# Cost estimates that pace the depthwise-convolution work queue in the second mixer

A Trainium2 kernel in Tile, reviewed for correctness before it was run.

## The reference

~~~python
import math
import jax, jax.numpy as jnp
from jax import lax
import numpy as np
D_MODEL = 2048
BATCH = 1
SEQ = 256
DEPTH = 2
N_MIXERS = 2
ATT_GROUPS = ((128, 1), (512, 4), (2048, 16))
N_GROUPS = len(ATT_GROUPS)
HEAD_DIM = 128
HEADS_PER_GROUP = D_MODEL // HEAD_DIM
ATT_WIDTH = HEADS_PER_GROUP * HEAD_DIM
A_IN_COLS = 3 * N_GROUPS * ATT_WIDTH + ATT_WIDTH
BLOCK = 128
N_BUCKETS = 32
MAX_DISTANCE = 2048
CONV_WIDTH = 31
CONV_CH = D_MODEL
B_IN_COLS = 3 * CONV_CH
EPS = 1e-6
N_A = (DEPTH + 1) // 2
N_B = DEPTH // 2
kernel_name = "hybrid_dilated_attn_conformer_conv"
def _rmsnorm(x, g):
    xf = x.astype(jnp.float32)
    y = xf * lax.rsqrt(jnp.mean(xf * xf, axis=-1, keepdims=True) + EPS) * g.astype(jnp.float32)
    return y.astype(x.dtype)
def _head_rms(t, g):
    tf = t.astype(jnp.float32)
    return tf * lax.rsqrt(jnp.mean(tf * tf, axis=-1, keepdims=True) + EPS) * g.astype(jnp.float32)
def _t5_bucket(dist):
    max_exact = N_BUCKETS // 2
    is_small = dist < max_exact
    ratio = jnp.log(jnp.maximum(dist, 1).astype(jnp.float32) / max_exact) / math.log(MAX_DISTANCE / max_exact)
    large = max_exact + (ratio * (N_BUCKETS - max_exact)).astype(jnp.int32)
    large = jnp.minimum(large, N_BUCKETS - 1)
    return jnp.where(is_small, dist, large)
def _dilated_window_attention(q, k, v, bias_table, window, dilation):
    B, S, H, Dh = q.shape
    steps = window // dilation
    L = S // dilation
    Lp = -(-L // BLOCK) * BLOCK
    nb = Lp // BLOCK
    def gather(t):
        t = t.reshape(B, L, dilation, H, Dh).transpose(0, 2, 1, 3, 4).reshape(B * dilation, L, H, Dh)
        t = jnp.pad(t, ((0, 0), (0, Lp - L), (0, 0), (0, 0)))
        return t.reshape(B * dilation, nb, BLOCK, H, Dh)
    def with_prev(t):
        prev = jnp.pad(t[:, :-1], ((0, 0), (1, 0), (0, 0), (0, 0), (0, 0)))
        return jnp.concatenate([prev, t], axis=2)
    qb = gather(q)
    kk = with_prev(gather(k))
    vv = with_prev(gather(v))
    s = jnp.einsum('bnqhd,bnkhd->bnhqk', qb, kk) * (Dh ** -0.5)
    qi = jnp.arange(BLOCK)[:, None] + BLOCK
    kj = jnp.arange(2 * BLOCK)[None, :]
    step = qi - kj
    in_window = (step >= 0) & (step <= steps)
    bucket = _t5_bucket(jnp.maximum(step, 0) * dilation)
    bias = bias_table.astype(jnp.float32)[bucket].transpose(2, 0, 1)
    blk_ok = (jnp.arange(nb)[:, None, None] > 0) | (kj[None] >= BLOCK)
    mask = in_window[None] & blk_ok
    s = jnp.where(mask[None, :, None], s + bias[None, None], -jnp.inf)
    m = jnp.max(s, axis=-1, keepdims=True)
    p = jnp.exp(s - m)
    l = jnp.sum(p, axis=-1, keepdims=True)
    o = jnp.einsum('bnhqk,bnkhd->bnqhd', p / l, vv)
    lse = (m + jnp.log(l))[..., 0].transpose(0, 1, 3, 2)
    o = o.reshape(B * dilation, Lp, H, Dh)[:, :L]
    o = o.reshape(B, dilation, L, H, Dh).transpose(0, 2, 1, 3, 4).reshape(B, S, H, Dh)
    lse = lse.reshape(B * dilation, Lp, H)[:, :L]
    lse = lse.reshape(B, dilation, L, H).transpose(0, 2, 1, 3).reshape(B, S, H)
    return o, lse
def _mixer_a(h, w_in, q_gain, k_gain, w_out, rel_bias):
    B, S, _ = h.shape
    proj = h @ w_in
    qkv = proj[..., :3 * N_GROUPS * ATT_WIDTH].reshape(B, S, N_GROUPS, 3, HEADS_PER_GROUP, HEAD_DIM)
    z = proj[..., 3 * N_GROUPS * ATT_WIDTH:]
    outs, lses = [], []
    for g, (window, dilation) in enumerate(ATT_GROUPS):
        q = _head_rms(qkv[:, :, g, 0], q_gain[g])
        k = _head_rms(qkv[:, :, g, 1], k_gain[g])
        v = qkv[:, :, g, 2].astype(jnp.float32)
        table = rel_bias[:, g * HEADS_PER_GROUP:(g + 1) * HEADS_PER_GROUP]
        o, lse = _dilated_window_attention(q, k, v, table, window, dilation)
        outs.append(o)
        lses.append(lse)
    w = jax.nn.softmax(jnp.stack(lses, axis=0), axis=0)
    o = jnp.sum(w[..., None] * jnp.stack(outs, axis=0), axis=0)
    y = o.reshape(B, S, ATT_WIDTH) * jax.nn.silu(z.astype(jnp.float32))
    return y.astype(h.dtype) @ w_out
def _mixer_b(h, w_in, b_in, conv_w, conv_b, ln_g, ln_b, w_out, b_out):
    proj = h @ w_in + b_in
    a, ga, z = jnp.split(proj, 3, axis=-1)
    u = a * jax.nn.sigmoid(ga)
    u = lax.conv_general_dilated(
        u, conv_w[:, None, :].astype(u.dtype), window_strides=(1,),
        padding=((CONV_WIDTH - 1, 0),), dimension_numbers=('NWC', 'WIO', 'NWC'),
        feature_group_count=CONV_CH) + conv_b
    uf = u.astype(jnp.float32)
    mu = jnp.mean(uf, axis=-1, keepdims=True)
    var = jnp.mean(jnp.square(uf - mu), axis=-1, keepdims=True)
    uf = (uf - mu) * lax.rsqrt(var + EPS) * ln_g.astype(jnp.float32) + ln_b.astype(jnp.float32)
    y = jax.nn.silu(uf) * jax.nn.silu(z.astype(jnp.float32))
    return y.astype(h.dtype) @ w_out + b_out
def setup_inputs(seed: int = 0) -> dict:
    key = jax.random.key(seed)
    ks = jax.random.split(key, 16)
    f32 = jnp.float32
    nrm = lambda k, shape, scale: jax.random.normal(k, shape, f32) * scale
    return {
        "x": nrm(ks[0], (BATCH, SEQ, D_MODEL), 1.0),
        "norm_g": 1.0 + nrm(ks[1], (DEPTH, D_MODEL), 0.02),
        "rel_bias": nrm(ks[2], (N_BUCKETS, N_GROUPS * HEADS_PER_GROUP), 0.3),
        "a_w_in": nrm(ks[3], (N_A, D_MODEL, A_IN_COLS), D_MODEL ** -0.5),
        "a_q_gain": 1.0 + nrm(ks[4], (N_A, N_GROUPS, HEAD_DIM), 0.02),
        "a_k_gain": 1.0 + nrm(ks[5], (N_A, N_GROUPS, HEAD_DIM), 0.02),
        "a_w_out": nrm(ks[6], (N_A, ATT_WIDTH, D_MODEL), ATT_WIDTH ** -0.5),
        "b_w_in": nrm(ks[7], (N_B, D_MODEL, B_IN_COLS), D_MODEL ** -0.5),
        "b_b_in": nrm(ks[8], (N_B, B_IN_COLS), 0.02),
        "b_conv_w": nrm(ks[9], (N_B, CONV_WIDTH, CONV_CH), CONV_WIDTH ** -0.5),
        "b_conv_b": nrm(ks[10], (N_B, CONV_CH), 0.02),
        "b_ln_g": 1.0 + nrm(ks[11], (N_B, CONV_CH), 0.02),
        "b_ln_b": nrm(ks[12], (N_B, CONV_CH), 0.02),
        "b_w_out": nrm(ks[13], (N_B, CONV_CH, D_MODEL), CONV_CH ** -0.5),
        "b_b_out": nrm(ks[14], (N_B, D_MODEL), 0.02),
    }
def reference(x, norm_g, rel_bias, a_w_in, a_q_gain, a_k_gain, a_w_out,
              b_w_in, b_b_in, b_conv_w, b_conv_b, b_ln_g, b_ln_b, b_w_out, b_b_out):
    for i in range(DEPTH):
        h = _rmsnorm(x, norm_g[i])
        j = i // N_MIXERS
        if i % N_MIXERS == 0:
            x = x + _mixer_a(h, a_w_in[j], a_q_gain[j], a_k_gain[j], a_w_out[j], rel_bias)
        else:
            x = x + _mixer_b(h, b_w_in[j], b_b_in[j], b_conv_w[j], b_conv_b[j],
                             b_ln_g[j], b_ln_b[j], b_w_out[j], b_b_out[j])
    return x
_drawn_inputs = setup_inputs
def setup_inputs(seed=0):
    import zlib
    import numpy as np
    out = dict(_drawn_inputs(seed))
    spreads = {}
    factors = {'norm_g': 4.993,
     'a_q_gain': 8.0,
     'a_k_gain': 8.0,
     'b_b_in': 5.621,
     'b_conv_b': 11.226,
     'b_ln_g': 28.649,
     'b_ln_b': 28.76,
     'b_b_out': 23.864}
    for name, (base, spread) in spreads.items():
        noise = np.random.default_rng([zlib.crc32(name.encode()), seed]).standard_normal(out[name].shape)
        drawn = base * np.exp(spread * noise) if base else spread * noise
        out[name] = __import__('jax').numpy.asarray(drawn.astype(out[name].dtype))
    for name, factor in factors.items():
        out[name] = (out[name] * factor).astype(out[name].dtype)
    return out
~~~

## The kernel before

This version passed the check below.

~~~python
import math
from contextlib import ExitStack
import numpy as np
import concourse.bass as bass
import concourse.tile as tile
from concourse import mybir
from concourse.masks import make_identity
from concourse._compat import with_exitstack
F32 = mybir.dt.float32
F32R = mybir.dt.float32r
AF = mybir.ActivationFunctionType
ALU = mybir.AluOpType
AX = mybir.AxisListType
P = 128
D = 2048
S = 256
KT = D // P
NH = 16
NG = 3
DILATION = (1, 4, 16)
WINDOW = (128, 512, 2048)
NSET = 8
CG = 5
TAPS = 31
EPS = 1e-6
NEG = -1.0e30
N_BUCKETS = 32
MAX_DISTANCE = 2048
V_G0, V_G1, V_QG, V_KG, V_BIN = 0, 16, 32, 35, 38
V_CB, V_LG, V_LB, V_BO, V_CW = 86, 102, 118, 134, 150
V_N = V_CW + KT * TAPS
V_HEAD = V_BIN
@with_exitstack
def hybrid_kernel(ctx: ExitStack, tc: tile.TileContext, x_perm, x_tok, x_nat, vecs, rel, onehot, maskrow,
                  w_in, w_out, v_in, v_out, b_out, out):
    nc = tc.nc
    cpool = ctx.enter_context(tc.tile_pool(name="cpool", bufs=1))
    wpool = ctx.enter_context(tc.tile_pool(name="wpool", bufs=5))
    bpool = ctx.enter_context(tc.tile_pool(name="bpool", bufs=1))
    dram = ctx.enter_context(tc.tile_pool(name="dram", bufs=1, space=bass.MemoryType.DRAM))
    psum = ctx.enter_context(tc.tile_pool(name="psum", bufs=1, space=bass.MemoryType.PSUM))
    ctx.enter_context(tc.manual_schedule())
    def bank(tag, name, bufs):
        return psum.tile([P, 512], F32, tag=tag, name=name, bufs=bufs)
    turns = {"acc": 0, "t": 0}
    ring = [0, 1, 2, 3]
    def acc_tile(name):
        turns["acc"] += 1
        return bank(f"acc{ring[turns['acc'] % len(ring)]}", name, 1)
    def t_tile(name, i=None):
        if i is None:
            turns["t"] += 1
            i = turns["t"] % 2
        return bank(f"t{i}", name, 1)
    N_A = NSET * CG * 8
    N_WO = N_A + 2 * KT
    N_VI = N_WO + 6 * KT
    N_ALL = N_VI + 2 * KT
    LEAD = 3
    steps = {}
    def at(n, fn, *args):
        steps.setdefault(n, []).append((fn, args))
    NGLU = 8
    NB = 12
    def source(n):
        if n < N_A:
            return w_in[n]
        if n < N_WO:
            return w_out[n - N_A]
        if n < N_VI:
            return v_in[n - N_WO]
        return v_out[n - N_VI]
    def low_engine(n):
        if n < N_WO + 12:
            return nc.gpsimd if N_A + 3 <= n < N_A + 16 else nc.vector
        if n < N_VI - 3:
            return nc.gpsimd
        return nc.vector if n % 3 == 1 else nc.gpsimd
    staged = {}
    def new_chunk(n):
        raw = wpool.tile([P, 1024], F32, tag="raw", name=f"raw{n}")
        hi = wpool.tile([P, 1024], F32R, tag="hi", name=f"hi{n}")
        lo = wpool.tile([P, 1024], F32R, tag="lo", name=f"lo{n}")
        staged[n] = hi, lo
        return raw, hi, lo
    def stage(n):
        raw, hi, lo = new_chunk(n)
        if n < 8:
            xr = load_x(n)
        nc.sync.dma_start(raw, source(n))
        if n < LEAD:
            split_halves(n, raw, hi, lo, xr)
            return
        nc.scalar.copy(hi, raw)
        if n < 8:
            split_x(n, xr)
        low_engine(n).tensor_tensor(lo, raw, hi.bitcast(F32), op=ALU.subtract)
    def split_halves(n, raw, hi, lo, xr):
        for i in range(2):
            sl = slice(i * 512, (i + 1) * 512)
            nc.scalar.copy(hi[:, sl], raw[:, sl])
            x_split(2 * n + i, xr[:, i, :])
            nc.vector.tensor_tensor(lo[:, sl], raw[:, sl], hi[:, sl].bitcast(F32), op=ALU.subtract)
    vec = cpool.tile([P, V_N], F32, name="vec")
    ident = cpool.tile([P, P], F32, name="ident")
    ones = cpool.tile([P, 1], F32, name="ones")
    nhalf = cpool.tile([P, 4], F32, name="nhalf")
    nc.gpsimd.memset(ones, 1.0)
    nc.gpsimd.memset(nhalf, -0.5)
    def rsqrt_mean(dst, src, count, n):
        nc.gpsimd.tensor_scalar(dst, src, 1.0 / count, EPS, op0=ALU.mult, op1=ALU.add)
        nc.gpsimd.tensor_tensor(dst, dst, nhalf[:, :n], op=ALU.pow)
    xh = bpool.tile([P, KT, S], F32R, tag="xh", name="xh")
    xl = bpool.tile([P, KT, S], F32R, tag="xl", name="xl")
    mixed = {}
    def open_mixed():
        mixed["h"] = bpool.tile([P, NH, S], F32R, tag="yh", name="yh")
        mixed["l"] = bpool.tile([P, NH, S], F32R, tag="yl", name="yl")
    ph1 = ExitStack()
    apool = ph1.enter_context(tc.tile_pool(name="apool", bufs=1))
    r0 = cpool.tile([P, 2], F32, name="r0")
    r0h = cpool.tile([P, 2], F32, name="r0h")
    gqk = cpool.tile([P, NG], F32, name="gqk")
    ssx = cpool.tile([P, 2, 2], F32, name="ssx")
    def x_split(k, xr):
        g0 = vec[:, V_G0 + k:V_G0 + k + 1]
        if k == 0:
            nc.vector.tensor_scalar(xh[:, k, :], xr, g0, None, op0=ALU.mult)
        else:
            nc.scalar.activation(xh[:, k, :], xr, AF.Copy, scale=g0)
        nc.vector.scalar_tensor_tensor(xl[:, k, :], xr, g0, xh[:, k, :].bitcast(F32), op0=ALU.mult, op1=ALU.subtract)
    def load_first():
        xr = apool.tile([P, 2, S], F32, tag="sc", name="xr0", bufs=2)
        nc.gpsimd.dma_start(vec[:, :V_HEAD], vecs[:, :V_HEAD])
        raw, hi, lo = new_chunk(0)
        for i in range(2):
            sl = slice(i * 512, (i + 1) * 512)
            nc.sync.dma_start(raw[:, sl], source(0)[:, sl])
            nc.scalar.dma_start(xr[:, i:i + 1], x_perm[:, i:i + 1, :])
        warm_up()
        split_halves(0, raw, hi, lo, xr)
    def load_x(c):
        xr = apool.tile([P, 2, S], F32, tag=("sc", "pr")[c % 2], name=f"xr{c}", bufs=2)
        nc.sync.dma_start(xr, x_perm[:, c * 2:(c + 1) * 2, :])
        return xr
    def split_x(c, xr):
        for i in range(2):
            x_split(c * 2 + i, xr[:, i, :])
    def load_tokens(i):
        if i == 0:
            mixed["x"] = bpool.tile([P, 4, D // 2], F32, tag="yh", name="x_tok")
        nc.sync.dma_start(mixed["x"][:, i, :], x_tok[i])
    def token_squares(i):
        xt = mixed["x"][:, i, :]
        nc.scalar.activation(xt, xt, AF.Square, accum_out=ssx[:, i % 2, i // 2:i // 2 + 1])
    def warm_up():
        ps = t_tile("ps_warm")
        for i in range(20):
            nc.tensor.transpose(ps[:, (i % 4) * P:(i % 4 + 1) * P], ident, ident)
        e = cpool.tile([P, 4], F32, name="e_warm")
        nc.scalar.activation(e, nhalf, AF.Exp)
    def token_sums(ps, c0, src):
        for b in range(2):
            nc.tensor.matmul(ps[:, c0 + b:c0 + b + 1], lhsT=src[:, b * P:(b + 1) * P], rhs=ones, start=True, stop=True)
    for i in range(4):
        at(4 + i, load_tokens, i)
        at(7 + i, token_squares, i)
    def first_norm():
        mixed.clear()
        st = cpool.tile([P, 2], F32, name="st_r0")
        nc.vector.tensor_tensor(st, ssx[:, :, 0], ssx[:, :, 1], op=ALU.add)
        rsqrt_mean(r0, st, D, 2)
        nc.gpsimd.tensor_scalar(r0h, r0, 0.5, 0.0, op0=ALU.mult, op1=ALU.add)
        nc.vector.scalar_tensor_tensor(gqk, vec[:, V_QG:V_QG + NG], P ** -0.5, vec[:, V_KG:V_KG + NG],
                                       op0=ALU.mult, op1=ALU.mult)
        nc.sync.dma_start(vec[:, V_HEAD:], vecs[:, V_HEAD:])
    btab = dram.tile([NH, 4096], F32, name="btab")
    brow = {}
    def bias_load(part):
        if part == 0:
            brow["rb"] = apool.tile([N_BUCKETS, NG * NH], F32, name="rb")
            nc.sync.dma_start(brow["rb"], rel)
            brow["oh"] = bpool.tile([N_BUCKETS, 4096], F32, tag="yl", name="oh")
            nc.sync.dma_start(brow["oh"], onehot)
        else:
            brow["row"] = bpool.tile([NH, 4096], F32, tag="yh", name="row")
            nc.sync.dma_start(brow["row"], bass.AP(tensor=maskrow.tensor, offset=maskrow.offset, ap=[[0, NH], [1, 4096]]))
    def bias_split(f):
        if f == 0:
            brow["hi"] = apool.tile([N_BUCKETS, NG * NH], F32R, name="rb_hi")
            brow["lo"] = apool.tile([N_BUCKETS, NG * NH], F32R, name="rb_lo")
            nc.scalar.copy(brow["hi"], brow["rb"])
            nc.vector.tensor_tensor(brow["lo"], brow["rb"], brow["hi"].bitcast(F32), op=ALU.subtract)
        brow["oh_r"] = apool.tile([N_BUCKETS, 1024], F32R, tag="pp", name=f"oh_r{f}", bufs=1)
        nc.scalar.copy(brow["oh_r"], brow["oh"][:, f * 1024:(f + 1) * 1024])
    def bias_rows(f, half):
        ps = t_tile(f"ps_b{f}_{half}")
        for g, c0, c1 in (((0, 0, 512),), ((1, 0, 256), (2, 256, 512)))[half]:
            for i, part in enumerate(("hi", "lo")):
                nc.tensor.matmul(ps[:NH, c0:c1], lhsT=brow[part][:, g * NH:(g + 1) * NH],
                                 rhs=brow["oh_r"][:, half * 512 + c0:half * 512 + c1], start=i == 0, stop=i == 1)
        row = brow["row"][:, f * 1024 + half * 512:f * 1024 + (half + 1) * 512]
        nc.vector.tensor_tensor(row, ps[:NH, :], row, op=ALU.add)
    def bias_store(f):
        sl = slice(f * 1024, (f + 1) * 1024)
        nc.scalar.dma_start(btab[:, sl], brow["row"][:, sl])
    for i in range(2):
        at(11 + i, bias_load, i)
    for f, e in enumerate((17, 21, 23, 25)):
        at(e - 1, bias_split, f)
        at(e, bias_rows, f, 0)
        at(e + 1, bias_rows, f, 1)
        at(e + 2, bias_store, f)
    biases = {}
    def load_bias(head):
        bt = apool.tile([P, 2, 512], F32, tag="bt", name=f"bt{head}", bufs=2)
        base = btab[:, :]
        for f in range(4):
            src = bass.AP(tensor=base.tensor, offset=base.offset + head * 4096 + f * 1024,
                          ap=[[1, 64], [128, 8], [1, 64]])
            p0 = (f % 2) * 64
            nc.sync.dma_start(bt[p0:p0 + 64, f // 2, :].rearrange("p (s i) -> p s i", s=8), src)
        biases[head] = bt
    acc_a = {}
    def project(n):
        hi, lo = staged.pop(n)
        cg, kc = divmod(n, 8)
        if kc == 0:
            acc_a[cg] = [acc_tile(f"acc{cg}_{b}") for b in range(2)]
        acc = acc_a[cg]
        order = [(b, p) for b in range(2) for p in range(3)]
        if n < 8:
            order.sort(key=lambda x: x[1])
        for i in range(2):
            k = kc * 2 + i
            wh, wl = hi[:, i * 512:(i + 1) * 512], lo[:, i * 512:(i + 1) * 512]
            for b, p in order:
                sl = slice(b * P, (b + 1) * P)
                nc.tensor.matmul(acc[b], lhsT=(xl if p == 1 else xh)[:, k, sl], rhs=wl if p == 2 else wh,
                                 start=k == 0 and p == 0, stop=k == KT - 1 and p == 2)
    class Set:
        pass
    sets = [Set() for _ in range(NSET)]
    for hs in range(NSET):
        sets[hs].qk, sets[hs].qn, sets[hs].rq, sets[hs].pq, sets[hs].pp = {}, {}, {}, {}, {}
        sets[hs].pz, sets[hs].gz = {}, {}
        sets[hs].hs = hs
    def qk_sums(hs, g):
        acc = acc_a[hs * CG + g]
        for b in range(2):
            n = f"{hs}_{g}_{b}"
            sq = apool.tile([P, 4, P], F32, tag="sq", name=f"sq{n}", bufs=2)
            nc.scalar.activation(sq, acc[b].rearrange("p (c d) -> p c d", c=4), AF.Square, scale=r0[:, b:b + 1])
            ss = apool.tile([P, 4], F32, tag="ss", name=f"ss{n}", bufs=2)
            nc.vector.tensor_reduce(ss, sq, op=ALU.add, axis=AX.X)
            rq = apool.tile([P, 4], F32, tag="rq", name=f"rq{n}", bufs=2)
            rsqrt_mean(rq, ss, P, 4)
            nc.gpsimd.tensor_scalar(rq, rq, r0[:, b:b + 1], 0.0, op0=ALU.mult, op1=ALU.add)
            sets[hs].rq[g, b] = rq
    def qk_norm(hs, g):
        acc = acc_a.pop(hs * CG + g)
        for b in range(2):
            qn = apool.tile([P, 4, P], F32, tag="qn", name=f"qn{hs}_{g}_{b}", bufs=2)
            nc.vector.tensor_tensor(qn, acc[b].rearrange("p (c d) -> p c d", c=4),
                                    sets[hs].rq[g, b][:, :, None].to_broadcast([P, 4, P]), op=ALU.mult)
            sets[hs].qn[g, b] = qn
    def qk_turn(hs, g, b):
        ps = t_tile(f"psq{hs}_{g}_{b}").rearrange("p (c d) -> p c d", c=4)
        qn = sets[hs].qn.pop((g, b))
        for c in range(4):
            nc.tensor.transpose(ps[:, c, :], qn[:, c, :], ident)
        sets[hs].pq[g, b] = ps
    def qk_split(hs, g, b):
        if b == 0:
            sets[hs].qk[g] = apool.tile([P, 4, 2, S], F32R, tag="qk", name=f"qk{hs}_{g}", bufs=3)
        qk = sets[hs].qk[g]
        ps = sets[hs].pq.pop((g, b))
        sl = slice(b * P, (b + 1) * P)
        qh, ql, kh, kl = qk[:, 0:2, 0, sl], qk[:, 0:2, 1, sl], qk[:, 2:4, 0, sl], qk[:, 2:4, 1, sl]
        nc.scalar.copy(qh, ps[:, 0:2])
        nc.scalar.activation(kh, ps[:, 2:4], AF.Copy, scale=gqk[:, g:g + 1])
        nc.vector.tensor_tensor(ql, ps[:, 0:2], qh.bitcast(F32), op=ALU.subtract)
        nc.vector.scalar_tensor_tensor(kl, ps[:, 2:4], gqk[:, g:g + 1], kh.bitcast(F32), op0=ALU.mult, op1=ALU.subtract)
    def v_split(hs, part, width):
        acc = acc_a[hs * CG + 3 + part]
        out_ = []
        for b in range(2):
            vh = apool.tile([P, width], F32R, tag=f"vh{part}", name=f"vh{hs}_{part}_{b}", bufs=2)
            vl = apool.tile([P, width], F32R, tag=f"vl{part}", name=f"vl{hs}_{part}_{b}", bufs=2)
            nc.scalar.activation(vh, acc[b][:, :width], AF.Copy, scale=r0[:, b:b + 1])
            nc.vector.scalar_tensor_tensor(vl, acc[b][:, :width], r0[:, b:b + 1], vh.bitcast(F32),
                                           op0=ALU.mult, op1=ALU.subtract)
            out_.append((vh, vl))
        if part == 0:
            sets[hs].v01 = out_
        else:
            sets[hs].v2 = out_
    def z_take(hs):
        acc = acc_a.pop(hs * CG + 4)
        sets[hs].zs = []
        for b in range(2):
            zs = apool.tile([P, S], F32, tag="zs", name=f"zs{hs}_{b}", bufs=2)
            nc.scalar.activation(zs, acc[b][:, 256:512], AF.Copy, scale=r0h[:, b:b + 1])
            sets[hs].zs.append(zs)
    def z_gate(hs, b):
        zs = sets[hs].zs[b]
        e = apool.tile([P, S], F32, tag="e", name=f"e{hs}_{b}", bufs=2)
        nc.scalar.activation(e, zs, AF.Tanh)
        nc.vector.scalar_tensor_tensor(zs, e, 1.0, zs, op0=ALU.add, op1=ALU.mult)
    class Unit:
        pass
    def scores(u):
        sl = slice(u.b * P, (u.b + 1) * P)
        u.ps = bank("s", f"s{u.n}", 1)
        u.py = t_tile(f"sy{u.n}").rearrange("p (g c k) -> p g c k", g=2, c=2)
        q, k = u.set.qk[0][:, u.h], u.set.qk[0][:, 2 + u.h]
        for n, (i, j) in enumerate(((0, 0), (0, 1), (1, 0))):
            nc.tensor.matmul(u.ps[:, :S], lhsT=q[:, i, sl], rhs=k[:, j, :], start=n == 0, stop=n == 2)
        for g in range(2):
            q, k = u.set.qk[1 + g][:, u.h], u.set.qk[1 + g][:, 2 + u.h]
            nc.tensor.matmul(u.py[:, g], lhsT=q[:, 0, sl], rhs=k[:, :, sl], start=True, stop=False, skip_group_check=True)
            nc.tensor.matmul(u.py[:, g, 0, :], lhsT=q[:, 1, sl], rhs=k[:, 0, sl], start=False, stop=True,
                             skip_group_check=True)
    def softmax(u):
        sc = apool.tile([P, 512], F32, tag="sc", name=f"sc{u.n}", bufs=2)
        u.m = apool.tile([P, 4], F32, tag="m", name=f"m{u.n}", bufs=4)
        bias = biases[u.head][:, u.b, :].rearrange("p (s i) -> p s i", s=8)[:, :, ::-1]
        s8 = sc.rearrange("p (s i) -> p s i", s=8)
        s4 = sc[:, S:].rearrange("p (g k) -> p g k", g=2)
        nc.vector.tensor_tensor(s8[:, 0:4], u.ps[:, :S].rearrange("p (s i) -> p s i", s=4), bias[:, 0:4], op=ALU.add)
        nc.vector.tensor_tensor(s8[:, 4:8].rearrange("p (g s) i -> p g s i", g=2),
                                u.py[:, :, 0, :].rearrange("p g (s i) -> p g s i", s=2),
                                bias[:, 4:8].rearrange("p (g s) i -> p g s i", g=2), op=ALU.add)
        nc.vector.tensor_tensor(s4, s4, u.py[:, :, 1, :], op=ALU.add)
        nc.vector.tensor_reduce(u.m[:, 1:2], sc, op=ALU.max, axis=AX.X, negate=True)
        u.pr = apool.tile([P, 4, P], F32, tag="pr", name=f"pr{u.n}", bufs=2)
        nc.scalar.activation(u.pr.rearrange("p a b -> p (a b)"), sc, AF.Exp, bias=u.m[:, 1:2], accum_out=u.m[:, 2:3])
    def weigh(u):
        nc.vector.reciprocal(u.m[:, 3:4], u.m[:, 2:3])
        zs = u.set.zs[u.b][:, u.h * P:(u.h + 1) * P]
        nc.vector.tensor_scalar(zs, zs, u.m[:, 3:4], None, op0=ALU.mult)
    def turn(u):
        u.pt = t_tile(f"pt{u.n}").rearrange("p (c q) -> p c q", c=4)
        for c in range(4):
            nc.tensor.transpose(u.pt[:, c, :], u.pr[:, c, :], ident)
    def split(u):
        if u.b == 0:
            u.set.pp[u.h] = apool.tile([P, 4, 4, P], F32R, tag="pp", name=f"pp{u.n}", bufs=1)
        pp = u.set.pp[u.h]
        hi, lo = pp[:, :, 1 + u.b, :], pp[:, :, 3 * u.b, :]
        nc.scalar.copy(hi, u.pt)
        nc.vector.tensor_tensor(lo, u.pt, hi.bitcast(F32), op=ALU.subtract)
    def values(st, h):
        pp, v01, v2 = st.pp.pop(h), st.v01, st.v2
        st.po = bank("o", f"o{st.hs}_{h}", 1)
        po = st.po
        cs = slice(h * P, (h + 1) * P)
        for i in range(2):
            vh, vl = v01[i]
            nc.tensor.matmul(po, lhsT=vh[:, cs], rhs=pp[:, i, :, :], start=i == 0, stop=False, skip_group_check=True)
            nc.tensor.matmul(po[:, P:3 * P], lhsT=vl[:, cs], rhs=pp[:, i, 1:3, :], start=False, stop=False,
                             skip_group_check=True)
        for b in range(2):
            q0 = (1 + b) * P
            for i, ((vh, vl), col) in enumerate(((v01[b], 2 + h), (v2[b], h))):
                cs = slice(col * P, (col + 1) * P)
                nc.tensor.matmul(po[:, 2 * b * P:2 * (b + 1) * P], lhsT=vh[:, cs], rhs=pp[:, 2 + i, 2 * b:2 * b + 2, :],
                                 start=False, stop=False, skip_group_check=True)
                nc.tensor.matmul(po[:, q0:q0 + P], lhsT=vl[:, cs], rhs=pp[:, 2 + i, 1 + b, :],
                                 start=False, stop=i == 1, skip_group_check=True)
    def gated(st, h):
        po = st.po.rearrange("p (c q) -> p c q", c=4)
        xs = apool.tile([P, 2, P], F32, tag="xs", name=f"xs{st.hs}_{h}", bufs=1)
        st.y = apool.tile([P, 2, P], F32, tag="y", name=f"y{st.hs}_{h}", bufs=2)
        nc.scalar.copy(xs, po[:, 0:4:3, :])
        nc.vector.tensor_tensor(st.y, po[:, 1:3, :], xs, op=ALU.add)
        nc.vector.tensor_tensor(st.y, st.y, st.gz.pop(h), op=ALU.mult)
    def y_split(st, h):
        head = 2 * st.hs + h
        src = st.y.rearrange("p b (f i) -> p (b f) i", f=2)
        if not mixed:
            open_mixed()
        hi = mixed["h"][:, head, :].rearrange("p (i f) -> p f i", f=4)
        lo = mixed["l"][:, head, :].rearrange("p (i f) -> p f i", f=4)
        nc.scalar.copy(hi, src)
        nc.vector.tensor_tensor(lo, src, hi.bitcast(F32), op=ALU.subtract)
    def z_turn(st, h):
        st.pz[h] = t_tile(f"pz{st.hs}_{h}")
        for b in range(2):
            nc.tensor.transpose(st.pz[h][:, b * P:(b + 1) * P], st.zs[b][:, h * P:(h + 1) * P], ident)
    def z_put(st, h):
        st.gz[h] = apool.tile([P, 2, P], F32, tag="gz", name=f"gz{st.hs}_{h}", bufs=2)
        nc.scalar.copy(st.gz[h].rearrange("p b q -> p (b q)"), st.pz.pop(h)[:, :2 * P])
    for hs in range(NSET):
        n0 = hs * CG * 8
        last = hs == NSET - 1
        for h in range(2):
            at(n0 + 34 + 2 * h, load_bias, 2 * hs + h)
        for g in range(NG):
            e = n0 + g * 8 + 7
            if e == 7:
                at(e + 4, first_norm)
                e += 4
            at(e + 1, qk_sums, hs, g)
            at(e + 3, qk_norm, hs, g)
            late = 2 * (hs > 0 and g == 0)
            at(e + late + 4, qk_turn, hs, g, 0)
            at(e + late + 5, qk_split, hs, g, 0)
            at(e + 3 * late // 2 + 5, qk_turn, hs, g, 1)
            at(e + 3 * late // 2 + 6, qk_split, hs, g, 1)
        at(n0 + 32, v_split, hs, 0, 512)
        e = n0 + 39
        at(e + 1 - last, v_split, hs, 1, 256)
        at(e + 1 - last, z_take, hs)
        at(e + 2 + last, z_gate, hs, 0)
        at(e + 3 + 2 * last, z_gate, hs, 1)
        for i in range(4):
            u = Unit()
            u.set, u.h, u.b, u.head, u.n = sets[hs], i // 2, i % 2, 2 * hs + i // 2, f"{hs}_{i}"
            t = e + 1 + 2 * i if last else e + 3 + 3 * i
            for dt, fn in ((0, scores), (1, softmax), (2, weigh), (3, turn), (4, split)):
                at(t + dt, fn, u)
            if u.b == 1:
                at(t + 5, values, sets[hs], u.h)
                if last and u.h == 0:
                    t += 2
                at(t + 4, z_turn, sets[hs], u.h)
                at(t + 5, z_put, sets[hs], u.h)
                at(t + 6 - (last and u.h == 0), gated, sets[hs], u.h)
                at(t + 7 - (last and u.h == 0), y_split, sets[hs], u.h)
    oacc = {}
    def three(acc, xh_, xl_, wh, wl, first, last):
        nc.tensor.matmul(acc, lhsT=xh_, rhs=wh, start=first, stop=False)
        nc.tensor.matmul(acc, lhsT=xl_, rhs=wh, start=False, stop=False)
        nc.tensor.matmul(acc, lhsT=xh_, rhs=wl, start=False, stop=last)
    def pair(accs, hi, lo, kc, mh, ml, blocks_first):
        order = [(i, b) for i in range(2) for b in range(2)]
        if blocks_first:
            order.sort(key=lambda x: x[1])
        for i, b in order:
            k, cs, ts = 2 * kc + i, slice(i * 512, (i + 1) * 512), slice(b * P, (b + 1) * P)
            three(accs[b], mh[:, k, ts], ml[:, k, ts], hi[:, cs], lo[:, cs], k == 0, k == KT - 1)
    def project_out(n, n0, mh, ml, tag):
        hi, lo = staged.pop(n)
        m = n - n0
        if m < KT:
            if m == 0:
                for cg in range(2):
                    oacc[cg] = [acc_tile(f"{tag}{cg}_{b}") for b in range(2)]
            for cg in range(2):
                cs = slice(cg * 512, (cg + 1) * 512)
                for b in range(2):
                    ts = slice(b * P, (b + 1) * P)
                    three(oacc[cg][b], mh[:, m, ts], ml[:, m, ts], hi[:, cs], lo[:, cs], m == 0, m == KT - 1)
            return
        cg, kc = divmod(m, 8)
        if kc == 0:
            oacc[cg] = [acc_tile(f"{tag}{cg}_{b}") for b in range(2)]
        pair(oacc[cg], hi, lo, kc, mh, ml, kc == 7)
    f = Set()
    def load_residual():
        f.x1 = bpool.tile([P, 2, D], F32, tag="xh", name="x1")
        for q in range(4):
            sl = slice(q * 512, (q + 1) * 512)
            at(N_A + 1 + 2 * q, nc.sync.dma_start, f.x1[:, :, sl], x_nat[:, :, sl])
    def open_second():
        ph1.close()
        f.pool = ctx.enter_context(tc.tile_pool(name="fpool", bufs=1))
        f.hh = f.pool.tile([P, KT, S], F32R, name="hh")
        f.hl = f.pool.tile([P, KT, S], F32R, name="hl")
        f.bo = f.pool.tile([P, 2 * D], F32, tag="gate", name="bo")
        f.d = bpool.tile([P, KT, S], F32, tag="xl", name="d")
        f.ss1 = f.pool.tile([P, 2, 4], F32, name="ss1")
        f.mu = f.pool.tile([P, S], F32, name="mu")
        f.sb = f.pool.tile([P, 512], F32, name="sb")
    def residual(cg):
        for b in range(2):
            xs = f.x1[:, b, cg * 512:(cg + 1) * 512]
            nc.vector.tensor_tensor(xs, oacc[cg][b], xs, op=ALU.add)
        oacc.pop(cg)
    def square_sum(cg):
        for b in range(2):
            sq = f.pool.tile([P, 512], F32, tag="ev", name=f"sq1_{cg}_{b}", bufs=4)
            nc.scalar.activation(sq, f.x1[:, b, cg * 512:(cg + 1) * 512], AF.Square, accum_out=f.ss1[:, b, cg:cg + 1])
    def x_turn(q):
        f.pt[q] = t_tile(f"px{q}").rearrange("p (c t) -> p c t", c=2)
        for c in range(2):
            for b in range(2):
                ct = 2 * q + c
                nc.tensor.transpose(f.pt[q][:, c, b * P:(b + 1) * P], f.x1[:, b, ct * P:(ct + 1) * P], ident)
    def h_split(q):
        ps = f.pt.pop(q)
        for c in range(2):
            ct = 2 * q + c
            g1 = vec[:, V_G1 + ct:V_G1 + ct + 1]
            nc.scalar.activation(f.hh[:, ct, :], ps[:, c], AF.Copy, scale=g1)
            nc.vector.scalar_tensor_tensor(f.hl[:, ct, :], ps[:, c], g1, f.hh[:, ct, :].bitcast(F32),
                                           op0=ALU.mult, op1=ALU.subtract)
    f.pt = {}
    at(N_A, load_residual)
    at(N_A + 14, open_second)
    for cg, e in enumerate((N_A + 15, N_A + 15, N_A + 23, N_A + 31)):
        at(e, residual, cg)
        e += 2 * (cg == 1)
        at(e + 1, square_sum, cg)
        for i in range(2):
            at(e + 1 + i, x_turn, 2 * cg + i)
            at(e + 2 + i, h_split, 2 * cg + i)
    def spread(ps, c0, col):
        for b in range(2):
            nc.tensor.matmul(ps[:, c0 + b * P:c0 + (b + 1) * P], lhsT=col[:, b:b + 1].to_broadcast([P, P]), rhs=ident,
                             start=True, stop=True)
    def r1_sums():
        st = f.pool.tile([P, 2], F32, name="st_r1")
        nc.vector.tensor_reduce(st, f.ss1, op=ALU.add, axis=AX.X)
        f.r1 = f.pool.tile([P, 2], F32, name="r1")
        rsqrt_mean(f.r1, st, D, 2)
    def bias_fetch():
        nc.sync.dma_start(f.bo[:, :D], bass.AP(tensor=b_out.tensor, offset=b_out.offset, ap=[[0, P], [1, D]]))
    def bias_add(b):
        nc.vector.tensor_tensor(f.x1[:, b, :], f.x1[:, b, :], f.bo[:, :D], op=ALU.add)
        if b == 1:
            f.gate = f.pool.tile([P, KT, S], F32, tag="gate", name="gate")
    at(N_WO + 1, r1_sums)
    at(N_WO - 4, bias_fetch)
    at(N_WO + 4, bias_add, 0)
    at(N_WO + 6, bias_add, 1)
    acc_b, ev_b, ps_g = {}, {}, {}
    def project_b(n):
        hi, lo = staged.pop(n)
        g, kc = divmod(n - N_WO, 8)
        if kc == 0:
            if g == 0:
                ring[:] = [i for i in ring if i != 3]
                open_convolution()
            acc_b[g] = [acc_tile(f"b{g}_{b}") for b in range(2)]
        pair(acc_b[g], hi, lo, kc, f.hh, f.hl, kc in (0, 7))
    def open_convolution():
        f.sums = bank("acc3", "sums", 1)
        f.chains = [bank("s", "c0", 1), bank("o", "c1", 1)]
        f.u = []
        for i in range(2):
            u = bpool.tile([P, 8, TAPS - 1 + S], F32, tag=("yh", "yl")[i], name=f"u{i}")
            nc.gpsimd.memset(u[:, :, :TAPS - 1], 0.0)
            f.u += [u[:, j, :] for j in range(8)]
    def take_group(g):
        accs = acc_b.pop(g)
        ev_b[g] = []
        for b in range(2):
            ev = f.pool.tile([P, 512], F32, tag="ev", name=f"ev{g}_{b}", bufs=4)
            nc.scalar.activation(ev, accs[b], AF.Copy, scale=f.r1[:, b:b + 1])
            ev_b[g].append(ev)
    def turn_group(g, part, t):
        ps = ps_g[g, part] = t_tile(f"pg{g}_{part}", t).rearrange("p (c t) -> p c t", c=2)
        for c in range(2):
            for b in range(2):
                ct = 2 * part + c
                nc.tensor.transpose(ps[:, c, b * P:(b + 1) * P], ev_b[g][b][:, ct * P:(ct + 1) * P], ident)
    line = []
    HALF_J = 6
    CHUNK = 2.72
    clock = [0.0]
    def busy(us):
        clock[0] += us
    def run_line(now):
        clock[0] = max(clock[0], now)
        while line and clock[0] < now + CHUNK:
            cost, fn, args = line.pop(0)[1:]
            fn(*args)
            busy(cost)
    def glu(g):
        pa, pg = ps_g.pop((g, 0)), ps_g.pop((g, 1))
        ev_b.pop(g)
        for c in range(2):
            j = 2 * g + c
            tg = f.pool.tile([P, S], F32, tag="tg", name=f"tg{j}", bufs=2)
            nc.scalar.activation(tg, pg[:, c], AF.Sigmoid, bias=vec[:, V_BIN + 16 + j:V_BIN + 17 + j])
            nc.vector.scalar_tensor_tensor(f.u[j][:, TAPS - 1:], pa[:, c], vec[:, V_BIN + j:V_BIN + j + 1], tg,
                                           op0=ALU.add, op1=ALU.mult)
            busy(0.4)
            at(f.n + 1, conv_line, j, f.u[j])
    def conv_line(j, u):
        c = []
        cw = V_CW + j * TAPS
        before = [i for i, x in enumerate(line) if x[0] == ("merge", j - 2)]
        first = (("first", j), 0.0, conv_first, (j, u, cw, c))
        if before:
            line.insert(before[0] + 1, first)
        else:
            conv_first(j, u, cw, c)
        for t in range(2, TAPS):
            line.append((("tap", j), 0.41, conv_tap, (u, cw, c, t)))
        line.append((("merge", j), 0.7, conv_merge, (j, c)))
    def conv_first(j, u, cw, c):
        c += [ps[:, j % 2 * S:(j % 2 + 1) * S] for ps in f.chains]
        nc.scalar.activation(c[0], u[:, 0:S], AF.Identity, scale=vec[:, cw:cw + 1], bias=vec[:, V_CB + j:V_CB + j + 1])
        nc.scalar.activation(c[1], u[:, 1:1 + S], AF.Copy, scale=vec[:, cw + 1:cw + 2])
    def conv_tap(u, cw, c, t):
        nc.vector.scalar_tensor_tensor(c[t % 2], u[:, t:t + S], vec[:, cw + t:cw + t + 1], c[t % 2],
                                       op0=ALU.mult, op1=ALU.add)
    def conv_merge(j, c):
        half = f.pool.tile([P, S], F32, tag="half", name=f"half{j}", bufs=2)
        if j <= HALF_J:
            nc.scalar.copy(half, c[1])
        else:
            nc.vector.tensor_tensor(half, c[1], f.mu, op=ALU.subtract)
        nc.vector.tensor_tensor(f.d[:, j, :], c[0], half, op=ALU.add)
        if j == 0:
            nc.scalar.copy(f.sums[:, S:], f.d[:, 0, :])
        elif j < HALF_J:
            nc.vector.tensor_tensor(f.sums[:, S:], f.sums[:, S:], f.d[:, j, :], op=ALU.add)
            busy(0.36)
            if j == HALF_J - 1:
                nc.scalar.copy(f.sb[:, :S], f.sums[:, S:])
                at(f.n + 2, mid_sums)
                at(f.n + 4, mid_spread)
        elif j == HALF_J:
            nc.vector.tensor_tensor(f.d[:, :j + 1, :], f.d[:, :j + 1, :], f.mu[:, None, :].to_broadcast([P, j + 1, S]),
                                    op=ALU.subtract)
            busy(2.2)
            for i in (0, j, *range(1, j)):
                squares(i)
        else:
            squares(j)
    def mid_sums():
        token_sums(f.sums, 0, f.sb[:, :S])
        f.mc = f.pool.tile([P, 2], F32, name="mc")
        nc.vector.tensor_scalar(f.mc, f.sums[:, :2], 1.0 / (HALF_J * P), None, op0=ALU.mult)
    def mid_spread():
        spread(f.sums, 0, f.mc)
        nc.scalar.copy(f.mu, f.sums[:, :S])
    def squares(j):
        d = f.d[:, j, :]
        if j == 0:
            nc.scalar.activation(f.sums[:, :S], d, AF.Square)
            return
        sq = f.pool.tile([P, S], F32, tag="sq1", name=f"lsq{j}", bufs=8)
        nc.scalar.activation(sq, d, AF.Square)
        if j == HALF_J:
            nc.scalar.copy(f.sums[:, S:], d)
        before = [i for i, x in enumerate(line) if x[0][0] == "sum"]
        place = before[-1] + 2 if before else 3
        line.insert(min(place, len(line)), (("sum", j), 0.75 if j > HALF_J else 0.4, gather, (j, sq)))
    def gather(j, sq):
        out_ = f.sb if j == KT - 1 else f.sums
        if j > HALF_J:
            nc.vector.tensor_tensor(out_[:, S:], f.sums[:, S:], f.d[:, j, :], op=ALU.add)
        nc.vector.tensor_tensor(out_[:, :S], f.sums[:, :S], sq, op=ALU.add)
        if j == KT - 1:
            ring[:] = [0, 1, 2, 3]
            at(f.n + 1, ln_sums)
    def ln_sums():
        f.ps = t_tile("ps_ln", 0)
        token_sums(f.ps, 0, f.sb[:, S:])
        token_sums(f.ps, 2, f.sb[:, :S])
        st = f.pool.tile([P, 4], F32, name="st_ln")
        nc.vector.tensor_scalar(st, f.ps[:, :4], 1.0 / D, None, op0=ALU.mult)
        vv = f.pool.tile([P, 2], F32, name="vv")
        nc.vector.tensor_tensor(vv, st[:, :2], st[:, :2], op=ALU.mult)
        nc.vector.tensor_tensor(vv, st[:, 2:4], vv, op=ALU.subtract)
        f.rn = f.pool.tile([P, 4], F32, name="rn")
        rsqrt_mean(f.rn[:, :2], vv, 1, 2)
        nc.vector.scalar_tensor_tensor(f.rn[:, 2:4], st[:, :2], -1.0, f.rn[:, :2], op0=ALU.mult, op1=ALU.mult)
        at(f.n + 1, ln_spread)
    def ln_spread():
        f.rnb = t_tile("ps_rn", 0).rearrange("p (a b) -> p a b", a=2)
        spread(f.rnb[:, 0, :], 0, f.rn[:, 0:2])
        spread(f.rnb[:, 1, :], 0, f.rn[:, 2:4])
        f.bh = bpool.tile([P, KT, S], F32R, tag="yh", name="bh")
        f.bl = bpool.tile([P, KT, S], F32R, tag="yl", name="bl")
        f.nq = {}
        for q in range(KT // 2):
            t = max(f.n + 1 + 3 * q // 2, N_VI + 2 * q - 6)
            for dt, fn in ((0, norm), (0, norm_silu), (1, norm_gate), (1, norm_high), (2, norm_low)):
                at(t + dt, fn, q)
    def norm(q):
        js = slice(2 * q, 2 * q + 2)
        uq = f.nq[q] = bank(("s", "o")[q % 2], f"nq{q}", 1).rearrange("p (a b) -> p a b", a=2)
        for i in range(2):
            nc.vector.tensor_tensor((f.d[:, js, :], uq)[i], f.d[:, js, :], f.rnb[:, i:i + 1, :].to_broadcast([P, 2, S]),
                                    op=(ALU.mult, ALU.add)[i])
    def norm_silu(q):
        for i in range(2):
            j = 2 * q + i
            nc.scalar.activation(f.nq[q][:, i, :], f.nq[q][:, i, :], AF.Silu, scale=vec[:, V_LG + j:V_LG + j + 1],
                                 bias=vec[:, V_LB + j:V_LB + j + 1])
    def norm_gate(q):
        js = slice(2 * q, 2 * q + 2)
        nc.vector.tensor_tensor(f.nq[q], f.nq[q], f.gate[:, js, :], op=ALU.mult)
    def norm_high(q):
        js = slice(2 * q, 2 * q + 2)
        nc.scalar.copy(f.bh[:, js, :], f.nq[q])
    def norm_low(q):
        js = slice(2 * q, 2 * q + 2)
        nc.vector.tensor_tensor(f.bl[:, js, :], f.nq.pop(q), f.bh[:, js, :].bitcast(F32), op=ALU.subtract)
    def z_silu(g, part):
        ps = ps_g.pop((g, part))
        for c in range(2):
            j = 4 * (g - NGLU) + 2 * part + c
            nc.scalar.activation(f.gate[:, j, :], ps[:, c], AF.Silu, bias=vec[:, V_BIN + 32 + j:V_BIN + 33 + j])
    for g in range(NB):
        e = N_WO + 8 * g + 7
        at(e, take_group, g)
        if g < NGLU:
            at(e + 1, turn_group, g, 1, 1)
            at(e + 1, turn_group, g, 0, 0)
            at(e + 2, glu, g)
        else:
            for part in range(2):
                at(e + 1 + 2 * part, turn_group, g, part, 1)
                at(e + 2 + 2 * part, z_silu, g, part)
    def store(cg):
        accs = oacc.pop(cg)
        for b in range(2):
            o = f.pool.tile([P, 512], F32, tag="ev", name=f"ob{cg}_{b}", bufs=4)
            for h in range(1 + (cg == 3 and b == 1)):
                sl = slice(h * S, (h + 1) * S) if cg == 3 and b == 1 else slice(0, 512)
                c0 = cg * 512
                nc.vector.tensor_tensor(o[:, sl], accs[b][:, sl], f.x1[:, b, c0 + sl.start:c0 + sl.stop], op=ALU.add)
                (nc.sync, nc.scalar)[h].dma_start(out[b * P:(b + 1) * P, c0 + sl.start:c0 + sl.stop], o[:, sl])
    for cg, m in enumerate((15, 15, 23, 31)):
        at(N_VI + m, store, cg)
    make_identity(nc, ident)
    load_first()
    for n in range(1, LEAD):
        stage(n)
    for n in range(N_ALL):
        f.n = n
        if n + LEAD < N_ALL:
            stage(n + LEAD)
        if n < N_A:
            project(n)
        elif n < N_WO:
            project_out(n, N_A, mixed["h"], mixed["l"], "wo")
        elif n < N_VI:
            project_b(n)
        else:
            project_out(n, N_VI, f.bh, f.bl, "vo")
        for fn, args in steps.pop(n, ()):
            fn(*args)
        if N_WO <= n:
            run_line(CHUNK * (n - N_WO))
def _bucket(dist):
    half = N_BUCKETS // 2
    d = np.maximum(dist, 1).astype(np.float32)
    ratio = np.log(d / np.float32(half)).astype(np.float32) / np.float32(math.log(MAX_DISTANCE / half))
    large = half + (ratio * np.float32(N_BUCKETS - half)).astype(np.int32)
    return np.where(dist < half, dist, np.minimum(large, N_BUCKETS - 1))
def _bias_constants():
    onehot = np.zeros((N_BUCKETS, 4, 8, 128), np.float32)
    mask = np.full((4, 8, 128), NEG, np.float32)
    for f in range(4):
        for s in range(8):
            g = 0 if s < 4 else 1 if s < 6 else 2
            fk = s if s < 4 else 2 * (f // 2) + s % 2
            dil, win = DILATION[g], WINDOW[g]
            for j in range(127):
                dist = 4 * (j - 63) + f - fk
                if dist >= 0 and dist % dil == 0 and dist <= win:
                    mask[f, s, j] = 0.0
                    onehot[int(_bucket(np.array(dist))), f, s, j] = 1.0
    return onehot.reshape(N_BUCKETS, 4096), mask.reshape(1, 4096)
def _groups(w):
    c = w.shape[1]
    return w.reshape(8, 2, P, c, 512).transpose(3, 0, 2, 1, 4).reshape(c * 8, P, 1024)
def _out_chunks(w):
    return np.concatenate([w[:, :1024].reshape(KT, P, 1024), _groups(w[:, 1024:].reshape(D, 2, 512))])
def kernel(**inputs):
    import concourse.bacc as _bacc
    import concourse.tile as _tile
    from concourse.bass_utils import run_bass_kernel_spmd as _run
    a = {k: np.asarray(v) for k, v in inputs.items()}
    x = a["x"][0]
    arrays = {}
    arrays["x_perm"] = x.reshape(64, 4, KT, P).transpose(3, 2, 1, 0).reshape(P, KT, S)
    arrays["x_tok"] = x.reshape(64, 4, D).transpose(1, 0, 2).reshape(2, P, 2, D // 2).transpose(2, 0, 1, 3).reshape(4, P, D // 2)
    arrays["x_nat"] = x.reshape(2, P, D).transpose(1, 0, 2)
    def cols(v):
        return v.reshape(-1, P).T
    arrays["vecs"] = np.concatenate([
        cols(a["norm_g"][0]), cols(a["norm_g"][1]), a["a_q_gain"][0].T, a["a_k_gain"][0].T,
        cols(a["b_b_in"][0]), cols(a["b_conv_b"][0]), cols(a["b_ln_g"][0]), cols(a["b_ln_b"][0]),
        cols(a["b_b_out"][0]),
        a["b_conv_w"][0].reshape(TAPS, KT, P).transpose(2, 1, 0).reshape(P, KT * TAPS)], axis=1)
    arrays["rel"] = a["rel_bias"]
    arrays["onehot"], arrays["maskrow"] = _bias_constants()
    w = a["a_w_in"][0].reshape(D, 10, NSET, 2 * P)
    order = [0, 1, 3, 4, 6, 7, 2, 5, 8, 9]
    w = np.stack([w[:, o] for o in order], axis=2)
    w = w.reshape(8, 2, P, NSET, CG, 512).transpose(3, 4, 0, 2, 1, 5)
    arrays["w_in"] = w.reshape(NSET * CG * 8, P, 1024)
    arrays["w_out"] = _out_chunks(a["a_w_out"][0])
    vi = a["b_w_in"][0].reshape(D, 3, 8, 2 * P)
    ag = vi[:, :2].transpose(0, 2, 1, 3).reshape(D, 8, 512)
    arrays["v_in"] = _groups(np.concatenate([ag, vi[:, 2].reshape(D, 4, 512)], axis=1))
    arrays["v_out"] = _out_chunks(a["b_w_out"][0])
    arrays["b_out"] = a["b_b_out"]
    arrays = {k: np.ascontiguousarray(v) for k, v in arrays.items()}
    nc = _bacc.Bacc("TRN2", target_bir_lowering=False, num_devices=1)
    args = [nc.dram_tensor(k, v.shape, mybir.dt.from_np(v.dtype), kind="ExternalInput").ap() for k, v in arrays.items()]
    args.append(nc.dram_tensor("out_t", (S, D), F32, kind="ExternalOutput").ap())
    with _tile.TileContext(nc) as tc:
        hybrid_kernel(tc, *args)
    r = _run(nc, [arrays], core_ids=[0])
    got = np.asarray(r.results[0]["out_t"])
    return got[None]
~~~

## The change

The convolution taps, merges and layer-norm partial sums of the second mixer sit in a software queue. `run_line` drains that queue between matmul chunks, using an estimated cost in microseconds for each entry. The change raises the estimate for a merge entry so that the modelled clock follows the Vector engine's real load more closely. No arithmetic and no buffer changes; only the chunk at which queued work is emitted can move.

~~~diff
--- before.py
+++ after.py
@@ -589,9 +589,9 @@
         else:
             conv_first(j, u, cw, c)
         for t in range(2, TAPS):
             line.append((("tap", j), 0.41, conv_tap, (u, cw, c, t)))
-        line.append((("merge", j), 0.7, conv_merge, (j, c)))
+        line.append((("merge", j), 0.8, conv_merge, (j, c)))
     def conv_first(j, u, cw, c):
         c += [ps[:, j % 2 * S:(j % 2 + 1) * S] for ps in f.chains]
         nc.scalar.activation(c[0], u[:, 0:S], AF.Identity, scale=vec[:, cw:cw + 1], bias=vec[:, V_CB + j:V_CB + j + 1])
         nc.scalar.activation(c[1], u[:, 1:1 + S], AF.Copy, scale=vec[:, cw + 1:cw + 2])
~~~

## The check

The check is the build for the chip, then a run in the instruction-level simulator with its race detector on. The run must end, and the outputs must be finite and agree with the reference within bounds. The ways it can end:

A. it passes
B. a data race: two accesses to the same memory (SBUF, PSUM or DRAM) that nothing orders, a PSUM bank conflict among them
C. a semaphore race: a wait that different increments can meet, or an increment or clear that is not ordered with a wait and can change what the wait sees
D. deadlock or hang: instructions wait on each other for ever, whether the build finds the cycle, the simulator stops, or the run times out
E. NaN or inf turns up in an output or on the way
F. wrong values: finite, but they differ from the reference by more than the check allows
G. a read of memory that was never written or still holds another tile's data, or an access out of bounds
H. the build refuses the kernel: no space, an operand or instruction that the hardware rules do not allow, or a check of the builder such as low-precision accumulation
I. the chip stops the program with an error

## The review, before the run

The cost is only a number in a Python model, but under `tc.manual_schedule()` that model fixes the program order. The question is which entries move to a later chunk and whether a consumer at a fixed chunk overtakes them. Let m = n − N_WO, so N_VI is m = 96.

**Queue arithmetic.** The first `glu` runs at m = 9 and its `conv_line` calls at m = 10. The 0.8 that `glu` charges at m = 9 is absorbed by `clock[0] = max(clock[0], now)`, so draining starts at 10 × 2.72 = 27.2. Two channel tiles arrive every 8 chunks (21.76) and cost more than 25, so the queue never empties before the end.

Cost ahead of `gather(15)`:
- taps: 16 × 29 × 0.41 = 190.24
- `glu`, groups 1 to 7: 14 × 0.4 = 5.6
- `busy(0.36)` for j = 1..5: 1.8
- `busy(2.2)` at `HALF_J`: 2.2
- sums for j = 1..6: 2.4
- sums for j = 7..14: 8 × 0.75 = 6.0
- merges: 16 × 0.7 = 11.2 before, 16 × 0.8 = 12.8 after

Before, `gather(15)` starts at 27.2 + 219.44 = 246.64. The limit of chunk 90 is 91 × 2.72 = 247.52, so it is emitted at m = 90 with 0.88 to spare.

After, it starts at 248.24, beyond that limit. `conv_merge(15)` still starts at 247.44 and is emitted at m = 90. Its cost then ends the loop, and `gather(15)` falls to m = 91.

**What follows from that.** `at(f.n + 1, ln_sums)` gives m = 92, and `ln_spread` is at m = 93 = N_VI − 3. There `t = max(f.n + 1 + 3 * q // 2, N_VI + 2 * q - 6)` gives N_VI − 2 for q = 0. `norm` is then at N_VI − 2, `norm_high` at N_VI − 1 and `norm_low` at N_VI.

In the main loop, `project_out(n, N_VI, f.bh, f.bl, "vo")` is emitted before `steps.pop(n, ())`. At n = N_VI it takes the `m < KT` branch and calls `three(..., ml[:, m, ts], ...)` with m = 0. That reads `f.bl[:, 0, :]`, while `norm_low(0)`, the first write to `bl`, is emitted later in the same chunk.

Tile tracks dependencies in program order, so it cannot make this matmul wait for a later write. The read becomes the earlier side of a WAR. `bl` has tag "yl" with one slot, previously held by `u1`, so the bytes are either another tile's or unowned. In the old version `norm_low(0)` landed at N_VI − 1, exactly in time.

**Other q values.** For q = 1, `norm_low` is at N_VI + 1 and its use at N_VI + 2. For q = 2 these are N_VI + 3 and N_VI + 4; for q = 3, N_VI + 4 and N_VI + 6. Later ones are safe. `bh` for q = 0 is written at N_VI − 1, in time.

**Checked and found safe.**
- `mid_spread` runs four chunks after merge 5. Merge 6 is at least 13.05 later (4.8 chunks), and steps run before `run_line`, so `f.mu` is ready.
- `conv_first` still waits behind merge j − 2 for its half of the chain banks.
- `ring[:] = [0, 1, 2, 3]` moves from m = 90 to 91. The neighbouring `acc_tile` calls are at m = 88 and 96, so bank rotation is unchanged, and `sums` is finished with acc3 before m = 96.
- `ps_ln` and `ps_rn` use t0, while the z groups use t1.
- `nq` banks: `norm(2)` at N_VI + 1 follows `norm_low(0)` at N_VI, and `norm(3)` at N_VI + 2 follows `norm_low(1)` at N_VI + 1. There is no slot cycle among them.
- Shapes, dtypes, weights and numerics are untouched.

**Least trusted place:** the hand-over from `ln_spread` to the first `project_out` of the last phase, where nothing asserts that `bl` has been written. The read precedes the write, so the likely report is a read of memory not written or still another tile's. A builder refusal or a slot deadlock is a weaker alternative.

A 3%, B 4%, C 1%, D 6%, E 4%, F 4%, G 71%, H 6%, I 1%

Forecast: G

## The result

The version read memory that it had not written, or went out of bounds.

~~~text
RuntimeError: Attempt to read data for sbuf tensor bl_11858 (id: 1968) accessed memory that's potentially conflicting with
  - u1_9267 (line 543, id: 1609)
~~~

## The repair

A later version passed the same check. Against the failing version:

~~~diff
--- before.py
+++ after.py
@@ -589,7 +589,7 @@
         else:
             conv_first(j, u, cw, c)
         for t in range(2, TAPS):
-            line.append((("tap", j), 0.41, conv_tap, (u, cw, c, t)))
+            line.append((("tap", j), 0.4, conv_tap, (u, cw, c, t)))
         line.append((("merge", j), 0.8, conv_merge, (j, c)))
     def conv_first(j, u, cw, c):
         c += [ps[:, j % 2 * S:(j % 2 + 1) * S] for ps in f.chains]
@@ -612,8 +612,9 @@
             busy(0.36)
             if j == HALF_J - 1:
                 nc.scalar.copy(f.sb[:, :S], f.sums[:, S:])
-                at(f.n + 2, mid_sums)
-                at(f.n + 4, mid_spread)
+                at(f.n + 1, token_sums, f.sums, 0, f.sb[:, :S])
+                at(f.n + 2, mid_spread)
+                at(f.n + 3, nc.scalar.copy, f.mu, f.sums[:, :S])
         elif j == HALF_J:
             nc.vector.tensor_tensor(f.d[:, :j + 1, :], f.d[:, :j + 1, :], f.mu[:, None, :].to_broadcast([P, j + 1, S]),
                                     op=ALU.subtract)
@@ -622,13 +623,10 @@
                 squares(i)
         else:
             squares(j)
-    def mid_sums():
-        token_sums(f.sums, 0, f.sb[:, :S])
-        f.mc = f.pool.tile([P, 2], F32, name="mc")
-        nc.vector.tensor_scalar(f.mc, f.sums[:, :2], 1.0 / (HALF_J * P), None, op0=ALU.mult)
     def mid_spread():
-        spread(f.sums, 0, f.mc)
-        nc.scalar.copy(f.mu, f.sums[:, :S])
+        mc = f.pool.tile([P, 2], F32, name="mc")
+        nc.vector.tensor_scalar(mc, f.sums[:, :2], 1.0 / (HALF_J * P), None, op0=ALU.mult)
+        spread(f.sums, 0, mc)
     def squares(j):
         d = f.d[:, j, :]
         if j == 0:
@@ -671,7 +669,7 @@
         f.nq = {}
         for q in range(KT // 2):
             t = max(f.n + 1 + 3 * q // 2, N_VI + 2 * q - 6)
-            for dt, fn in ((0, norm), (0, norm_silu), (1, norm_gate), (1, norm_high), (2, norm_low)):
+            for dt, fn in ((0, norm), (0, norm_silu), (1, norm_gate), (1, norm_high), (1, norm_low)):
                 at(t + dt, fn, q)
     def norm(q):
         js = slice(2 * q, 2 * q + 2)
~~~

## Which parts matter

Each of these was run through the same check:

- only the part of the repair at lines 592 to 592 (from `line.append((("tap", j), 0.41, conv_tap, (u, cw, c, t)))`) of the failing version: passed the check
- only the part of the repair at lines 674 to 674 (from `for dt, fn in ((0, norm), (0, norm_silu), (1, norm_gate), (1, norm_hig`) of the failing version: passed the check

## Why

**The fault.** No buffer changed, but the program order did. Merge entries went from 0.7 to 0.8 in `line.append((("merge", j), 0.8, conv_merge, (j, c)))`. `run_line` emits queued work only while `clock[0] < now + CHUNK`. Sixteen merges add 1.6 to the modelled clock ahead of the last entry, `gather(15)`.

Let m = n − N_WO, so that N_VI is m = 96. By the review's count, `gather(15)` started at 246.64 before the change. The limit of chunk 90 is 91 × 2.72 = 247.52, which left a margin of 0.88. After the change it starts at 248.24 and falls to m = 91.

The rest follows in fixed steps:
- `ln_sums` comes at m = 92.
- `ln_spread` comes at m = 93, which is N_VI − 3.
- For q = 0, `t = max(f.n + 1 + 3 * q // 2, N_VI + 2 * q - 6)` gives N_VI − 2.
- The entry `(2, norm_low)` therefore lands at N_VI.

In chunk N_VI the main loop calls `project_out(n, N_VI, f.bh, f.bl, "vo")` before `steps.pop(n, ())`. The second matmul of `three` takes `ml[:, m, ts]` with m = 0, which is `bl`. The first write to `bl`, in `norm_low(0)`, is emitted after it. Before the change that write was at N_VI − 1.

`bl` has tag "yl" in a pool with `bufs=1`, and the previous "yl" tile is `u1`. A tile gets its slot at its first write, so at this read the bytes still belong to `u1`. The tool names exactly that pair: a read of `bl` "potentially conflicting with" `u1`. It does not name the reading instruction; the matmul is found by reading the code.

**The repair.** Two parts each passed alone, so either one is enough.

- **Tap cost 0.41 to 0.4.** This takes 16 × 29 × 0.01 = 4.64 off the clock, so `gather(15)` starts at 243.60. The limits of chunks 88 and 89 are 242.08 and 244.80, so it is emitted at m = 89. `norm_low(0)` then lands at N_VI − 2, ahead of the read. The order is really restored, but it still rests on an estimate: about 3.9 more would bring the fault back.
- **`(1, norm_low)` in place of `(2, norm_low)`.** With `gather(15)` still at m = 91, `norm_low(0)` lands at N_VI − 1. It follows `norm_high`, whose output it reads, in the same chunk's list. For q = 1 it lands at N_VI, and the first use is at N_VI + 2. This shortens the hand-over itself and buys one chunk of lateness.

Both are cures for this schedule, since the write now precedes the read; neither silences the check. Neither makes the order a guarantee, because nothing ties the first `project_out` of the last phase to `norm_low(0)`.

The rewrite around `mid_sums` and `mid_spread` has nothing to do with the fault. It moves the steps that produce `f.mu` and charges nothing to the clock, so `gather(15)` stays at m = 91. Both single-part runs passed without it. By reading, that rewrite alone would still fail; not run.

The evidence does not settle whether any further fault lay behind this one in the failing version; its run stopped at this read. The passes of the single parts make that unlikely.

## On a chip

By the code it would do harm: the matmul precedes the write in program order, so Tile gives it no wait on that write, and if `bl` takes the single "yl" slot the matmul would read leftover `u1` values as the low part of k-tile 0. That would put finite wrong values into output columns 0 to 1023, since the later column groups read `bl` after it is written. This rests on the code alone; no run on a chip is shown.

## The review in hindsight

The review was right in letter and place. The deciding step was to treat the cost as a change of program order and total it with real numbers: 246.64 against a limit of 247.52 before, 248.24 after. It then carried the one-chunk slip through `ln_sums`, `ln_spread` and the formula for `t`, and noticed that the main loop emits `project_out` ahead of the chunk's steps. Without that last point, `norm_low` at N_VI would have looked just in time.

It left open whether the bytes would be "either another tile's or unowned"; the tool reported another tile's, `u1`, the previous holder it had named. Its clearing of `f.mu`, the `ring` rotation and the `nq` banks is consistent with the two single-part runs, which passed; the `norm_low` run keeps the chunks of `f.mu` and of the `ring` reset, but it moves the last read of `nq` itself. No real flaw shows in the argument.

## What to carry to other kernels

Where a cost model decides the order in which a manually scheduled kernel emits its instructions, a changed cost constant can change the program order. Multiply the change in cost by the number of entries ahead of each queued entry that later steps depend on, and compare the sum with the margin there; here, at the last entry, 16 × 0.1 overran a margin of 0.88. Then follow the slip to each consumer at a fixed position, and check whether a chunk's consumer is emitted before or after that chunk's deferred writes.
